# A change to a kernel

A Trainium2 kernel in Tile. Each change is traced through the code before it is run; then its result is given, and at the end why.

## The inputs

From the reference program:

~~~python
D_MODEL = 2048
BATCH = 1
SEQ = 128
DEPTH = 1
DEC_BATCH = 1
DEC_SEQ = 256
PAST_LEN = 128
GRID_W = 64
N_DIR = 2
A_W = D_MODEL // 2
B_W = D_MODEL - A_W
DK_A = 128
DV_A = 128
H_A = A_W // DV_A
DV_B = 256
DK_B = DV_B // 2
H_B = B_W // DV_B
CONV_W = 3
CHUNK = 64
FFN = 4 * D_MODEL
EPS = 1e-6
SPLIT_SIZES = (3 * A_W, A_W, N_DIR * H_A, N_DIR * H_A,
               H_B * DK_B, H_B * DK_B, B_W, B_W, N_DIR * H_B, N_DIR * H_B)
PROJ_W = sum(SPLIT_SIZES)
kernel_name = "hybrid_deltanet_mlstm_diffusion_step"
_drawn_inputs = setup_inputs
def setup_inputs(seed: int = 0) -> dict:
    key = jax.random.key(seed)
    ks = jax.random.split(key, 32)
    nrm = jax.random.normal
    d = D_MODEL
    dt = jnp.exp(jax.random.uniform(ks[17], (DEPTH, N_DIR, H_A), minval=np.log(1e-3), maxval=np.log(1e-1)))
    return {
        'x_prompt': nrm(ks[0], (BATCH, SEQ, d), jnp.float32),
        'x_sample': nrm(ks[1], (DEC_BATCH, DEC_SEQ, d), jnp.float32),
        'state_delta': 0.05 * nrm(ks[2], (DEC_BATCH, DEPTH, N_DIR, H_A, DK_A, DV_A), jnp.float32),
        'state_mlstm_C': 0.1 * nrm(ks[3], (DEC_BATCH, DEPTH, N_DIR, H_B, DK_B, DV_B), jnp.float32),
        'state_mlstm_n': 0.1 * nrm(ks[4], (DEC_BATCH, DEPTH, N_DIR, H_B, DK_B), jnp.float32),
        'state_mlstm_m': 0.5 * nrm(ks[5], (DEC_BATCH, DEPTH, N_DIR, H_B), jnp.float32),
        'c': nrm(ks[6], (DEC_BATCH, d), jnp.float32),
        'c_ctx': nrm(ks[7], (d,), jnp.float32),
        'w_ada': 0.5 * d ** -0.5 * nrm(ks[8], (DEPTH, d, 6 * d), jnp.float32),
        'b_ada': 0.01 * nrm(ks[9], (DEPTH, 6 * d), jnp.float32),
        'norm_mix_pre': 1.0 + 0.05 * nrm(ks[10], (DEPTH, d), jnp.float32),
        'norm_mix_post': 1.0 + 0.05 * nrm(ks[11], (DEPTH, d), jnp.float32),
        'norm_ffn_pre': 1.0 + 0.05 * nrm(ks[12], (DEPTH, d), jnp.float32),
        'norm_ffn_post': 1.0 + 0.05 * nrm(ks[13], (DEPTH, d), jnp.float32),
        'w_in': d ** -0.5 * nrm(ks[14], (DEPTH, d, PROJ_W), jnp.float32),
        'conv_w': CONV_W ** -0.5 * nrm(ks[15], (DEPTH, 3 * A_W, CONV_W), jnp.float32),
        'a_log': jnp.log(jax.random.uniform(ks[16], (DEPTH, N_DIR, H_A), minval=1.0, maxval=16.0)),
        'dt_bias': dt + jnp.log(-jnp.expm1(-dt)),
        'norm_a': 1.0 + 0.05 * nrm(ks[18], (DEPTH, DV_A), jnp.float32),
        'mlstm_ibias': -1.0 + 0.1 * nrm(ks[19], (DEPTH, N_DIR, H_B), jnp.float32),
        'mlstm_fbias': jax.random.uniform(ks[20], (DEPTH, N_DIR, H_B), minval=3.0, maxval=6.0),
        'norm_b': 1.0 + 0.05 * nrm(ks[21], (DEPTH, DV_B), jnp.float32),
        'w_out': d ** -0.5 * nrm(ks[22], (DEPTH, d, d), jnp.float32),
        'w_ffn1': d ** -0.5 * nrm(ks[23], (DEPTH, d, FFN), jnp.float32),
        'w_ffn2': FFN ** -0.5 * nrm(ks[24], (DEPTH, FFN, d), jnp.float32),
    }
def setup_inputs(seed=0):
    import zlib
    import numpy as np
    out = dict(_drawn_inputs(seed))
    spreads = {}
    factors = {'state_delta': 3.509,
     'state_mlstm_C': 8.0,
     'state_mlstm_n': 8.0,
     'state_mlstm_m': 8.0,
     'norm_mix_post': 3.918,
     'norm_ffn_pre': 3.9,
     'norm_ffn_post': 3.881,
     'norm_a': 5.056,
     'norm_b': 6.202}
    for name, (base, spread) in spreads.items():
        noise = np.random.default_rng([zlib.crc32(name.encode()), seed]).standard_normal(out[name].shape)
        drawn = base * np.exp(spread * noise) if base else spread * noise
        out[name] = __import__('jax').numpy.asarray(drawn.astype(out[name].dtype))
    for name, factor in factors.items():
        out[name] = (out[name] * factor).astype(out[name].dtype)
    return out
~~~

## The kernel

This version passes the check below. Parts that the changes do not touch are left out, as marked.

~~~python
import math
from contextlib import ExitStack
from types import SimpleNamespace
import numpy as np
import concourse.bacc as bacc
import concourse.bass as bass
import concourse.tile as tile
from concourse import mybir
from concourse.bass_utils import run_bass_kernel_spmd
from concourse.masks import make_identity
F32 = mybir.dt.float32
F32R = mybir.dt.float32r
ALU = mybir.AluOpType
AF = mybir.ActivationFunctionType
AX = mybir.AxisListType
PSUM = bass.MemoryType.PSUM
DRAM = bass.MemoryType.DRAM
P = 128
D = 2048
NK = D // P
NT = 3
TOK = NT * P
HA = 8
HB = 4
DVB = 256
FFN = 4 * D
EPS = 1e-6
NEG = -1e30
DKS = P ** -0.5
C_Q, C_K, C_V, C_AG = 0, 1024, 2048, 3072
C_GA = 4096
C_BQ, C_BK, C_BV, C_BO = 4128, 4640, 5152, 6176
C_GB = 7200
TSEL = ((0, 0, 128), (1, 128, 384))
def setup(S):
    nc, tc, A = S.nc, S.tc, S.A
    cp, tp = S.cp, S.tp
    c = S.c = SimpleNamespace()
    crow = tp.tile([32, P], F32, name="crow")
    nc.sync.dma_start(crow[0:16], A.c_ctx.rearrange("(k p) -> k p", p=P))
    nc.sync.dma_start(crow[16:32], A.c[0].rearrange("(k p) -> k p", p=P))
    prow = tp.tile([P, P], F32, name="prow")
    nc.sync.dma_start(prow[0:96], A.b_ada[0].rearrange("(k p) -> k p", p=P))
    nc.sync.dma_start(prow[96:112], A.norm_mix_pre[0].rearrange("(k p) -> k p", p=P))
    nc.sync.dma_start(prow[112:128], A.norm_ffn_pre[0].rearrange("(k p) -> k p", p=P))
    prow2 = tp.tile([32, P], F32, name="prow2")
    nc.sync.dma_start(prow2[0:16], A.norm_mix_post[0].rearrange("(k p) -> k p", p=P))
    nc.sync.dma_start(prow2[16:32], A.norm_ffn_post[0].rearrange("(k p) -> k p", p=P))
    c.ident = cp.tile([P, P], F32, name="ident")
    make_identity(nc, c.ident)
    c.ones = cp.tile([P, P], F32, name="ones")
    nc.vector.memset(c.ones, 1.0)
    zer = tp.tile([P, P], F32, name="zer")
    nc.vector.memset(zer, 0.0)
    c.tri, c.mneg = [], []
    for d in range(2):
        sgn = 1 if d == 0 else -1
        t = cp.tile([P, P], F32, name=f"tri{d}")
        nc.gpsimd.affine_select(out=t, in_=c.ones, compare_op=ALU.is_ge, fill=0.0, base=0,
                                pattern=[[sgn, P]], channel_multiplier=-sgn)
        c.tri.append(t)
        m = cp.tile([P, P], F32, name=f"mneg{d}")
        nc.gpsimd.affine_select(out=m, in_=zer, compare_op=ALU.is_ge, fill=NEG, base=0,
                                pattern=[[sgn, P]], channel_multiplier=-sgn)
        c.mneg.append(m)
    c.nhalf = cp.tile([P, 1], F32, name="nhalf")
    nc.vector.memset(c.nhalf, -0.5)
    c.sel = cp.tile([P, 2], F32, name="sel")
    nc.vector.tensor_reduce(c.sel, c.ident.rearrange("p (j r) -> p r j", r=32)[:, 0:2, :],
                            op=ALU.add, axis=AX.X)
    ps = S.pm.tile([P, 512], F32, tag="m", name="ps_c")
    crs = tp.tile([32, P], F32, name="crs")
    nc.scalar.activation(crs, crow, AF.Silu)
    nc.tensor.transpose(ps[:, 0:32], crs, c.ident[0:32, 0:32])
    c.scz = cp.tile([P, NK, 32], F32, name="scz")
    nc.vector.memset(c.scz, 0.0)
    for v in range(2):
        nc.vector.tensor_copy(c.scz[:, :, v], ps[:, 16 * v:16 * v + 16])
    ps = S.pm.tile([P, 512], F32, tag="m", name="ps_p")
    nc.tensor.transpose(ps[:, 0:P], prow, c.ident)
    nc.tensor.transpose(ps[:, P:P + 32], prow2, c.ident[0:32, 0:32])
    c.pcol = cp.tile([P, P + 32], F32, name="pcol")
    nc.vector.tensor_copy(c.pcol, ps[:, 0:P + 32])
    c.scol = [cp.tile([P, NK, 2], F32, name=f"scol{i}") for i in range(2)]
    c.tcol = [cp.tile([P, NK, 2], F32, name=f"tcol{i}") for i in range(2)]
    c.gcol = [cp.tile([P, 2, NK], F32, name=f"gcol{i}") for i in range(2)]
def setup2(S):
    nc, A, c, cp = S.nc, S.A, S.c, S.cp
    c.cw = cp.tile([P, 24, 3], F32, name="cw")
    nc.gpsimd.dma_start(c.cw, A.conv_w[0].rearrange("(b p) j -> p b j", p=P))
    c.na = cp.tile([P, 1], F32, name="na")
    nc.gpsimd.dma_start(c.na, A.norm_a[0].rearrange("(p o) -> p o", o=1))
    c.nb = cp.tile([P, 2], F32, name="nb")
    nc.gpsimd.dma_start(c.nb, A.norm_b[0].rearrange("(b p) -> p b", p=P))
    c.alog = cp.tile([P, 16], F32, name="alog")
    nc.gpsimd.dma_start(c.alog, A.a_log[0].rearrange("d h -> (d h)").partition_broadcast(P))
    c.gbias = cp.tile([P, 32], F32, name="gbias")
    for i, ap in enumerate((A.dt_bias, A.mlstm_fbias, A.mlstm_ibias, A.state_mlstm_m)):
        o, n = ((0, 16), (16, 8), (24, 8), (0, 8))[i]
        src = ap[0].rearrange("d h -> (d h)") if i < 3 else ap[0, 0].rearrange("d h -> (d h)")
        if i < 3:
            nc.gpsimd.dma_start(c.gbias[:, o:o + n], src.partition_broadcast(P))
        else:
            c.m0b = cp.tile([P, 8], F32, name="m0b")
            nc.gpsimd.dma_start(c.m0b, src.partition_broadcast(P))
    c.m0row = cp.tile([64, 1], F32, name="m0row")
    nc.vector.memset(c.m0row, 0.0)
    for d in range(2):
        nc.gpsimd.dma_start(c.m0row[32 * d:32 * d + 4], A.state_mlstm_m[0, 0, d].rearrange("(h o) -> h o", o=1))
    c.wgate = S.ga.tile([P, NK, 48], F32, name="wgate")
    nc.gpsimd.dma_start(c.wgate[:, :, 0:32], A.w_in[0, :, C_GA:C_GA + 32].rearrange("(k p) n -> p k n", p=P))
    nc.gpsimd.dma_start(c.wgate[:, :, 32:48], A.w_in[0, :, C_GB:C_GB + 16].rearrange("(k p) n -> p k n", p=P))
def ada_mod(S, c0):
    nc, c = S.nc, S.c
    ps = S.pm.tile([P, 512], F32, tag="m", name="ps_ada")
    for kc in range(8):
        raw = S.wp.tile([P, 2, 512], F32, tag="raw", name="raw_ada", bufs=4)
        nc.sync.dma_start(raw, S.A.w_ada[0, kc * 256:(kc + 1) * 256, c0:c0 + 512].rearrange("(k p) n -> p k n", p=P))
        for kk in range(2):
            kt = 2 * kc + kk
            j = kt % 4
            nc.tensor.matmul(ps[32 * j:32 * j + 32, :], lhsT=c.scz[:, kt, :], rhs=raw[:, kk, :],
                             start=kt < 4, stop=kt >= 12)
    row = S.wk.tile([P, 512], F32, tag="modrow", name="modrow")
    nc.scalar.copy(row, ps)
    return row
def ada_cols(S, sec, qi):
    nc, c = S.nc, S.c
    c0 = sec * D + qi * 512
    row = ada_mod(S, c0)
    ps = S.pm.tile([P, 512], F32, tag="m", name="ps_col")
    for i in range(4):
        nc.tensor.matmul(ps[:, 2 * i:2 * i + 2], lhsT=row[:, P * i:P * i + P], rhs=c.sel, start=True, stop=True)
    pv = ps[:, 0:8].rearrange("p (k v) -> p k v", v=2)
    k0 = 4 * qi
    bias = c.pcol[:, sec * 16 + k0:sec * 16 + k0 + 4].unsqueeze(2).to_broadcast([P, 4, 2])
    if sec in (0, 3):
        nc.vector.tensor_tensor(c.tcol[sec // 3][:, k0:k0 + 4, :], pv, bias, op=ALU.add)
    elif sec in (2, 5):
        tmp = S.wk.tile([P, 4, 2], F32, tag="adatmp", name="adatmp")
        nc.vector.tensor_tensor(tmp, pv, bias, op=ALU.add)
        post = c.pcol[:, P + 16 * (sec // 3) + k0:][:, 0:4].unsqueeze(2).to_broadcast([P, 4, 2])
        nc.vector.tensor_tensor(c.gcol[sec // 3][:, :, k0:k0 + 4].rearrange("p v k -> p k v"), tmp, post, op=ALU.mult)
    else:
        tmp = S.wk.tile([P, 4, 2], F32, tag="adatmp", name="adatmp")
        nc.vector.tensor_tensor(tmp, pv, bias, op=ALU.add)
        pre = c.pcol[:, 96 + 16 * (sec // 3) + k0:][:, 0:4].unsqueeze(2).to_broadcast([P, 4, 2])
        nc.vector.scalar_tensor_tensor(c.scol[sec // 3][:, k0:k0 + 4, :], in0=tmp, scalar=1.0, in1=pre,
                                       op0=ALU.add, op1=ALU.mult)
def gate_rows(S, i):
    nc, c = S.nc, S.c
    ps = S.pm.tile([P, 512], F32, tag="m", name="ps_gr")
    nc.tensor.transpose(ps[0:32, 0:P], c.gcol[i].rearrange("p v k -> p (v k)"), c.ident)
    g = S.wk.tile([32, P], F32, tag="grow", name="grow")
    nc.vector.tensor_copy(g, ps[0:32, 0:P])
    nc.gpsimd.dma_start(S.gpd[i].rearrange("v (k p) -> (v k) p", p=P), g)
def rstd_of(S, ss, n, inv, tag):
    nc = S.nc
    v = S.wk.tile([P, n], F32, tag=tag + "v", name=tag + "v")
    nc.vector.tensor_scalar(v, ss, inv, EPS, op0=ALU.mult, op1=ALU.add)
    r = S.wk.tile([P, n], F32, tag=tag + "r", name=tag + "r")
    nc.gpsimd.tensor_tensor(r, v, S.c.nhalf.to_broadcast([P, n]), op=ALU.pow)
    return r
def build_hT(S, xs, kt, which, pool, ptag):
    nc, c = S.nc, S.c
    ps = pool.tile([P, 512], F32, tag=ptag, name="ps_hT")
    for t in range(NT):
        nc.tensor.transpose(ps[:, t * P:(t + 1) * P], xs[t][:, kt * P:(kt + 1) * P], c.ident)
    h = S.wk.tile([P, TOK], F32, tag="hfull", name="hfull")
    for v, a, b in TSEL:
        nc.vector.tensor_scalar(h[:, a:b], ps[:, a:b], c.scol[which][:, kt, v:v + 1], c.tcol[which][:, kt, v:v + 1],
                                op0=ALU.mult, op1=ALU.add)
    hi, lo = S.hT(kt)
    nc.scalar.copy(hi, h)
    nc.vector.tensor_tensor(lo, h, hi.bitcast(F32), op=ALU.subtract)
def alloc_act(S):
    hh = [[S.hp.tile([P, 8, TOK], F32R, tag=f"h{a}{b}", name=f"h{a}{b}") for b in range(2)] for a in range(2)]
    return lambda kt: (hh[kt // 8][0][:, kt % 8, :], hh[kt // 8][1][:, kt % 8, :])
def wchunk(S, srcs):
    nc = S.nc
    raw = S.wp.tile([P, 2, 512], F32, tag="raw", name="raw", bufs=4)
    o = 0
    for ap in srcs:
        n = ap.shape[1]
        nc.sync.dma_start(raw[:, :, o:o + n], ap.rearrange("(k p) n -> p k n", p=P))
        o += n
    hi = S.wp.tile([P, 2, 512], F32R, tag="whi", name="whi")
    nc.scalar.copy(hi, raw)
    lo = S.wp.tile([P, 2, 512], F32R, tag="wlo", name="wlo")
    nc.vector.tensor_tensor(lo, raw, hi.bitcast(F32), op=ALU.subtract)
    return hi, lo
def gemm(S, fm, wsrc, kps, act, evac, psum=None):
    nc = S.nc
    ns = 4 if fm else 3
    psum = psum or (lambda s: S.pg.tile([P, 512], F32, tag="g", name="ps_g"))
    ps = [None] * ns
    for i, kp in enumerate(kps):
        hi, lo = wchunk(S, wsrc(kp))
        for s in range(ns):
            if ps[s] is None:
                ps[s] = psum(s)
            for kk in range(2):
                ah, al = act(2 * kp + kk)
                st = i == 0 and kk == 0
                sp = i == len(kps) - 1 and kk == 1
                if fm:
                    w = slice(s * P, s * P + P)
                    o = ps[s][:, 0:TOK]
                    nc.tensor.matmul(o, lhsT=hi[:, kk, w], rhs=al, start=st, stop=False)
                    nc.tensor.matmul(o, lhsT=hi[:, kk, w], rhs=ah, start=False, stop=False)
                    nc.tensor.matmul(o, lhsT=lo[:, kk, w], rhs=ah, start=False, stop=sp)
                else:
                    w = slice(s * P, s * P + P)
                    o = ps[s]
                    nc.tensor.matmul(o, lhsT=al[:, w], rhs=hi[:, kk, :], start=st, stop=False)
                    nc.tensor.matmul(o, lhsT=ah[:, w], rhs=hi[:, kk, :], start=False, stop=False)
                    nc.tensor.matmul(o, lhsT=ah[:, w], rhs=lo[:, kk, :], start=False, stop=sp)
            if i == len(kps) - 1:
                evac(s, ps[s])
def wcols(w, c0, n=512):
    return lambda kp: [w[kp * 256:(kp + 1) * 256, c0:c0 + n]]
def phase1(S):
    nc, tc, A, c = S.nc, S.tc, S.A, S.c
    S.hT = alloc_act(S)
    S.bqk = [S.mp.tile([P, 2, TOK], F32, tag=f"bqk{h}", name=f"bqk{h}") for h in range(HB)]
    S.vaug = [S.mp.tile([P, HB, DVB + 1], F32, tag=f"vaug{t}", name=f"vaug{t}") for t in range(NT)]
    with tc.tile_pool(name="p1", bufs=1, reuse_waits="tile") as p1:
        xs = []
        ss = p1.tile([P, NT], F32, name="ssx")
        for t in range(NT):
            x = p1.tile([P, D], F32, name=f"x{t}")
            src = A.x_prompt[0] if t == 0 else A.x_sample[0, (t - 1) * P:t * P]
            nc.scalar.dma_start(x, src)
            xs.append(x)
        for t in range(NT):
            junk = p1.tile([P, D], F32, tag="junk", name="junk", bufs=1)
            nc.scalar.activation(junk, xs[t], AF.Square, accum_out=ss[:, t:t + 1])
        r = rstd_of(S, ss, NT, 1.0 / D, "rx")
        for t in range(NT):
            nc.vector.tensor_scalar(xs[t], xs[t], r[:, t:t + 1], None, op0=ALU.mult)
        bo = [[p1.tile([P, 512], F32, name=f"bo{n}{t}") for t in range(NT)] for n in range(2)]
        w_in = A.w_in[0]
        def acc(kq, dst, src):
            if kq == 0:
                nc.scalar.copy(dst, src)
            else:
                nc.vector.tensor_tensor(dst, src, dst, op=ALU.add)
        for kq in range(4):
            ada_cols(S, 0, kq)
            ada_cols(S, 1, kq)
            for kt in range(4 * kq, 4 * kq + 4):
                build_hT(S, xs, kt, 0, S.pm, "m")
            kps = (2 * kq, 2 * kq + 1)
            for i, c0 in enumerate((C_BQ, C_BK)):
                gemm(S, True, wcols(w_in, c0), kps, S.hT,
                     lambda s, ps, i=i: acc(kq, S.bqk[s][:, i, :], ps[:, 0:TOK]))
            for n in range(2):
                gemm(S, False, wcols(w_in, C_BV + 512 * n), kps, S.hT,
                     lambda s, ps, n=n: acc(kq, S.vaug[s][:, 2 * n:2 * n + 2, 0:DVB],
                                            ps.rearrange("p (a b) -> p a b", a=2)))
            def bo_evac(s, ps, n):
                acc(kq, bo[n][s], ps)
                if kq == 3:
                    nc.scalar.activation(bo[n][s], bo[n][s], AF.Sigmoid)
                    nc.gpsimd.dma_start(S.gbd[s][:, n * 512:n * 512 + 512], bo[n][s])
            for n in range(2):
                gemm(S, False, wcols(w_in, C_BO + 512 * n), kps, S.hT, lambda s, ps, n=n: bo_evac(s, ps, n))
    for t in range(NT):
        nc.vector.memset(S.vaug[t][:, :, DVB:DVB + 1], 1.0)
def gates_proj(S):
    nc, c = S.nc, S.c
    ps = S.pm.tile([P, 512], F32, tag="m", name="ps_gates")
    for t in range(NT):
        for kt in range(NK):
            for i, a in enumerate(S.hT(kt)):
                nc.tensor.matmul(ps[:, 48 * t:48 * t + 48], lhsT=a[:, t * P:(t + 1) * P].bitcast(F32),
                                 rhs=c.wgate[:, kt, :], start=kt == 0 and i == 0, stop=kt == NK - 1 and i == 1)
    gt = S.ga.tile([P, NT, 48], F32, name="gt")
    nc.vector.tensor_copy(gt, ps[:, 0:144].rearrange("p (t n) -> p t n", t=NT))
    return gt
def gates(S, gt):
    nc, c, gp = S.nc, S.c, S.gp
    G = S.G = SimpleNamespace()
    T = lambda n, name: gp.tile([P, NT, n], F32, name=name)
    X = lambda n, name: S.ga.tile([P, NT, n], F32, name=name)
    z = X(24, "gz")
    bc = lambda ap, n: ap.unsqueeze(1).to_broadcast([P, NT, n])
    nc.vector.tensor_tensor(z[:, :, 0:16], gt[:, :, 0:16], bc(c.gbias[:, 0:16], 16), op=ALU.add)
    nc.vector.tensor_tensor(z[:, :, 16:24], gt[:, :, 40:48], bc(c.gbias[:, 16:24], 8), op=ALU.add)
# ... lines 290 to 296 left out
    ea = S.ga.tile([P, 16], F32, name="gea")
# ... lines 298 to 316 left out
    ps = S.pm.tile([P, 512], F32, tag="m", name="ps_cum")
# ... lines 318 to 332 left out
    B = X(8, "bcum")
# ... lines 334 to 340 left out
    G.apad = S.ga.tile([P, NT, 64], F32, name="apad")
# ... lines 342 to 345 left out
    ps = S.pm.tile([P, 512], F32, tag="m", name="ps_arow")
    for t in range(NT):
        nc.tensor.matmul(ps[0:64, t * P:(t + 1) * P], lhsT=G.apad[:, t, :], rhs=c.ident, start=True, stop=True)
    arow = S.ga.tile([64, TOK], F32, name="arow")
    nc.vector.tensor_copy(arow, ps[0:64, 0:TOK])
    mrow = S.ga.tile([64, TOK], F32, name="mrow")
# ... lines 352 to 361 left out
    G.nmrow = S.ga.tile([64, TOK], F32, name="nmrow")
    nc.vector.tensor_scalar(G.nmrow, mrow, -1.0, None, op0=ALU.mult)
    ps = S.pm.tile([P, 512], F32, tag="m", name="ps_mcol")
# ... lines 365 to 372 left out
    mtp = S.ga.tile([P, 8], F32, name="mtp")
# ... lines 374 to 380 left out
def mlstm_head(S, h):
    nc, c, G, wk = S.nc, S.c, S.G, S.ml
    qT, kT = S.bqk[h][:, 0, :], S.bqk[h][:, 1, :]
    cn = wk.tile([P, 2, DVB + 1], F32, tag="cn", name="cn")
# ... lines 385 to 387 left out
    qk = wk.tile([P, 5, P], F32, tag="qk", name="qk")
    p0 = S.pm.tile([P, 512], F32, tag="m", name="ps_qk0")
# ... lines 390 to 392 left out
    kn = wk.tile([P, P], F32, tag="kn", name="kn")
    nc.vector.tensor_copy(kn, p0[:, P:2 * P])
    p1 = S.pm.tile([P, 512], F32, tag="m", name="ps_qk1")
# ... lines 396 to 400 left out
    for d in range(2):
        col = 32 * d + h
        dh = 4 * d + h
        pb = S.pm.tile([P, 512], F32, tag="m", name="ps_nm")
        nc.tensor.matmul(pb[:, 0:TOK], lhsT=c.ident[0:64, col:col + 1].to_broadcast([64, P]), rhs=G.nmrow,
                         start=True, stop=True)
        E = wk.tile([P, 4, P], F32, tag="E", name="E")
# ... lines 408 to 414 left out
        eM = wk.tile([P, 2, P], F32, tag="eM", name="eM")
        nc.scalar.activation(eM, pb[:, P:TOK].rearrange("p (a b) -> p a b", a=2), AF.Exp, bias=c.m0b[:, dh:dh + 1])
        last = P - 1 if d == 0 else 0
        ksc = wk.tile([P, 1], F32, tag="ksc", name="ksc")
# ... lines 419 to 425 left out
        qs = wk.tile([P, 2, P], F32, tag="qs", name="qs")
        nc.vector.scalar_tensor_tensor(qs, in0=qT[:, P:TOK].rearrange("p (a b) -> p a b", a=2), scalar=DKS, in1=eM,
                                       op0=ALU.mult, op1=ALU.mult)
        ks = wk.tile([P, P], F32, tag="ks", name="ks")
        nc.vector.tensor_scalar(ks, kn, ksc, None, op0=ALU.mult)
        pc = S.pm.tile([P, 512], F32, tag="m", name="ps_cn")
        nc.tensor.matmul(pc[:, 0:DVB + 1], lhsT=ks, rhs=S.vaug[0][:, h, :], start=True, stop=True)
        cf = wk.tile([P, DVB + 1], F32, tag="cf", name="cf")
# ... lines 434 to 436 left out
        for it in range(NT):
            pn = S.pm.tile([P, 512], F32, tag="m", name="ps_num")
# ... lines 439 to 447 left out
            den = wk.tile([P, 1], F32, tag="den", name="den", bufs=3)
# ... lines 449 to 456 left out
    ss = wk.tile([P, NT], F32, tag="mss", name="mss")
    for t in range(NT):
        junk = wk.tile([P, DVB], F32, tag="mjunk", name="mjunk")
        nc.scalar.activation(junk, hs[t], AF.Square, accum_out=ss[:, t:t + 1])
    r = rstd_of(S, ss, NT, 1.0 / DVB, "rm")
    gb = wk.tile([P, NT, DVB], F32, tag="gb", name="gb")
# ... lines 463 to 466 left out
def split_T(S, tiles, ncol, dst):
    nc, c = S.nc, S.c
    ps = S.pm.tile([P, 512], F32, tag="m", name="ps_yT")
    for t in range(NT):
        nc.tensor.transpose(ps[:, t * P:(t + 1) * P], tiles[t], c.ident)
    hi, lo = dst
    nc.scalar.activation(hi, ps[:, 0:TOK], AF.Copy, scale=ncol)
    nc.vector.scalar_tensor_tensor(lo, in0=ps[:, 0:TOK], scalar=ncol, in1=hi.bitcast(F32),
                                   op0=ALU.mult, op1=ALU.subtract)
def conv_silu(S, ps, blk, dst):
    nc, c = S.nc, S.c
    w = lambda j: c.cw[:, blk, j:j + 1]
    tmp = S.dl.tile([P, TOK], F32, tag="cv", name="cv")
    nc.scalar.activation(tmp, ps[:, 0:TOK], AF.Copy, scale=w(1))
# ... lines 481 to 491 left out
def delta_static(S):
    nc, dl = S.nc, S.dl
    S.Tm = [dl.tile([P, 6, P], F32, name=f"Tm{d}", bufs=1) for d in range(2)]
    S.Nc = dl.tile([P, 6, 64], F32, name="Nc", bufs=1)
    for t in S.Tm + [S.Nc]:
        nc.gpsimd.memset(t, 0.0)
def delta_qk(S, q):
    w_in = S.A.w_in[0]
    sl = S.dl.tile([P, 4, TOK], F32, tag="slq", name="slq", bufs=2)
    gemm(S, True, lambda kp: [w_in[kp * 256:(kp + 1) * 256, o + 256 * q:o + 256 * q + 256] for o in (C_Q, C_K)],
         range(8), S.hT, lambda s, ps: conv_silu(S, ps, 8 * (s // 2) + 2 * q + s % 2, sl[:, s, :]))
    return sl
def delta_v(S, q):
    sl = [S.dl.tile([P, 2, TOK], F32, tag="slv", name="slv", bufs=2) for _ in range(2)]
    gemm(S, True, wcols(S.A.w_in[0], C_V + 256 * q), range(8), S.hT,
         lambda s, ps: conv_silu(S, ps, 16 + 2 * q + s, sl[s // 2][:, s % 2, :]))
    return sl
def delta_quarter(S, q, sqk, sv):
    nc, c, G, dl = S.nc, S.c, S.G, S.dl
    pt = lambda nm: S.pm.tile([P, 512], F32, tag="m", name=nm)
    qT = [sqk[:, h, :] for h in range(2)]
    kT = [sqk[:, 2 + h, :] for h in range(2)]
    col = lambda g, d, t, h: g[:, t, 8 * d + 2 * q + h:8 * d + 2 * q + h + 1]
    ps = pt("ps_ss")
    for i in range(4):
        sq = dl.tile([P, TOK], F32, tag="sq", name="sq")
# ... lines 518 to 521 left out
    ss = dl.tile([P, 12], F32, tag="ss", name="ss")
    nc.vector.tensor_scalar(ss, ps[:, 0:12], EPS, None, op0=ALU.add)
    pw = dl.tile([P, 12], F32, tag="pw", name="pw")
# ... lines 525 to 527 left out
    nk = dl.tile([P, 6], F32, tag="nk", name="nk")
    nc.vector.tensor_tensor(nk, ss[:, 6:12], pw[:, 6:12], op=ALU.mult)
    nc.vector.tensor_tensor(pw[:, 6:12], pw[:, 6:12], pw[:, 6:12], op=ALU.mult)
    w = dl.tile([P, 2, 2, NT], F32, tag="w", name="w")
    wn = dl.tile([P, 2, 2, NT], F32, tag="wn", name="wn")
# ... lines 533 to 536 left out
    Am = [dl.tile([P, 6, P], F32, tag=f"Am{d}", name=f"Am{d}", bufs=1) for d in range(2)]
    at = [[None, None] for _ in range(2)]
    qe = [[None, None] for _ in range(2)]
    for h in range(2):
# ... lines 541 to 545 left out
        for d in range(2):
# ... lines 547 to 550 left out
            DT = dl.tile([P, NT, P], F32, tag="DT", name="DT")
# ... lines 552 to 555 left out
            eg = dl.tile([P, 2 * P], F32, tag="eg", name="eg")
# ... lines 557 to 560 left out
            at[h][d] = S.da.tile([P, NT, P], F32, tag="at", name="at", bufs=4)
            nc.vector.tensor_tensor(at[h][d], pP[:, 0:TOK].rearrange("p (t n) -> p t n", t=NT), DT, op=ALU.mult)
            qe[h][d] = dl.tile([P, 2 * P], F32, tag="qe", name="qe", bufs=4)
            nc.gpsimd.tensor_tensor(qe[h][d], qT[h][:, P:TOK], eg, op=ALU.mult)
    vn, kd = [], [[[None] * NT, [None] * NT] for _ in range(2)]
    for h in range(2):
# ... lines 567 to 571 left out
        v = S.da.tile([P, NT, P], F32, tag="vn", name="vn", bufs=2)
# ... lines 573 to 575 left out
        for d in range(2):
            for t in (0, 1 + d):
                k = S.da.tile([P, P], F32, tag="kd", name="kd", bufs=8)
# ... lines 579 to 581 left out
    dA = [dr.tile([P, 6, 32], F32, tag=f"dA{d}", name=f"dA{d}") for d in range(2)]
    dX = dr.tile([48, 32, 32], F32, tag="dX", name="dX")
    tA = dl.tile([P, 6, 32], F32, tag="tA", name="tA", bufs=1)
    X = dl.tile([48, 32, 32], F32, tag="X", name="X", bufs=1)
# ... lines 586 to 595 left out
    tmp = dl.tile([48, 256], F32, tag="Xt", name="Xt", bufs=1)
# ... lines 597 to 605 left out
    Nd = [dl.tile([P, 6, 32], F32, tag=f"Nd{d}", name=f"Nd{d}", bufs=1) for d in range(2)]
# ... lines 607 to 610 left out
    for b in range(4):
# ... lines 612 to 614 left out
        nc.gpsimd.tensor_copy(Nc[bb, :, 32 * (b % 2):32 * (b % 2) + 32], Nd[b // 2][bb])
    sl = lambda o, n=32: slice(o, o + n)
    v6 = lambda ps, n: ps[:, 0:6 * n].rearrange("p (u c) -> p u c", u=6)
    pw_ = pt("ps_w32")
    W = v6(pw_, 32)
# ... lines 620 to 624 left out
    Ws = dl.tile([P, 6, 32], F32, tag="Ws", name="Ws")
# ... lines 626 to 643 left out
    W = v6(pt("ps_w64"), 64)
    for u in range(6):
        nc.tensor.matmul(W[hi, u, :], lhsT=Am[0][lo, u, hi], rhs=Nc[lo, u, :], start=True, stop=True)
        nc.tensor.matmul(W[lo, u, :], lhsT=Am[1][hi, u, lo], rhs=Nc[hi, u, :], start=True, stop=True)
    W64 = dl.tile([P, 6, 64], F32, tag="W64", name="W64", bufs=1)
    nc.vector.tensor_copy(W64, W)
    T = v6(pt("ps_t64"), 64)
    for u in range(6):
        nc.tensor.matmul(T[lo, u, :], lhsT=W64[hi, u, :], rhs=Tm[0][hi, u, hi], start=True, stop=True)
        nc.tensor.matmul(T[hi, u, :], lhsT=W64[lo, u, :], rhs=Tm[1][lo, u, lo], start=True, stop=True)
    nc.vector.tensor_copy(Tm[0][lo, :, hi], T[lo])
    nc.scalar.copy(Tm[1][hi, :, lo], T[hi])
    for h in range(2):
        hh = 2 * q + h
        S0 = [S.da.tile([P, P], F32, tag="S0", name="S0", bufs=4) for _ in range(2)]
        for d in range(2):
            nc.gpsimd.dma_start(S0[d], S.A.state_delta[0, 0, d, hh])
        vv = [[None] * NT, [None] * NT]
        Sin = [[None] * NT, [None] * NT]
        for step in range(3):
            for d in range(2):
                t = (0, 1 + d, 2 - d)[step]
                tt = slice(t * P, (t + 1) * P)
                if step == 0:
                    r = vn[h][:, t, :]
                else:
                    if step == 1:
                        Sin[d][t] = S0[d]
                    pk = pt("ps_ks")
                    nc.tensor.matmul(pk[:, 0:P], lhsT=kT[h][:, tt], rhs=Sin[d][t], start=True, stop=True)
                    r = S.da.tile([P, P], F32, tag="r", name="r")
                    nc.vector.scalar_tensor_tensor(r, in0=pk[:, 0:P], scalar=col(G.negc, d, t, h), in1=vn[h][:, t, :],
                                                   op0=ALU.mult, op1=ALU.add)
                pz = pt("ps_z")
                nc.tensor.matmul(pz[:, 0:P], lhsT=S.Tm[d][:, 3 * h + t, :], rhs=r, start=True, stop=True)
                v = S.da.tile([P, P], F32, tag="vv", name="vv", bufs=6)
                nc.scalar.activation(v, pz[:, 0:P], AF.Copy, scale=w[:, d, h, t:t + 1])
                vv[d][t] = v
                if step < 2:
                    pS = pt("ps_S")
                    nc.tensor.matmul(pS[:, 0:P], lhsT=kd[h][d][t], rhs=v, start=True, stop=True)
                    Sn = S.da.tile([P, P], F32, tag="Sn", name="Sn", bufs=4)
                    if step == 0:
                        nc.scalar.copy(Sn, pS[:, 0:P])
                        nc.gpsimd.dma_start(S.O.delta[0, 0, d, hh], Sn)
                    else:
                        nc.vector.scalar_tensor_tensor(Sn, in0=S0[d], scalar=col(G.egl, d, t, h), in1=pS[:, 0:P],
                                                       op0=ALU.mult, op1=ALU.add)
                        Sin[d][2 - d] = Sn
        for t in range(NT):
            po = pt("ps_o")
            ops = []
            for d in range(2):
                if t > 0:
                    ops.append((qe[h][d][:, (t - 1) * P:t * P], Sin[d][t]))
                ops.append((at[h][d][:, t, :], vv[d][t]))
            for n, (l, r) in enumerate(ops):
                nc.tensor.matmul(po[:, 0:P], lhsT=l, rhs=r, start=n == 0, stop=n == len(ops) - 1)
            nc.vector.tensor_copy(S.yA[t][:, hh * P:(hh + 1) * P], po[:, 0:P])
            junk = S.da.tile([P, P], F32, tag="ojunk", name="ojunk")
            nc.scalar.activation(junk, po[:, 0:P], AF.Square, accum_out=S.ssA[:, hh, t:t + 1])
    rv = S.rq[:, 2 * q:2 * q + 2, :]
    f = S.da.tile([P, 2, NT], F32, tag="f", name="f")
    nc.vector.tensor_tensor(f, rv, rv, op=ALU.mult)
    nc.vector.tensor_tensor(f, f, S.ssA[:, 2 * q:2 * q + 2, :], op=ALU.mult)
    r = rstd_of(S, f.rearrange("p h t -> p (h t)"), 6, 1.0 / P, "rd")
    nc.vector.tensor_tensor(S.fA[:, 2 * q:2 * q + 2, :], r.rearrange("p (h t) -> p h t", h=2), rv, op=ALU.mult)
def ag_block(S, n):
    nc, c = S.nc, S.c
    ga = [None] * NT
    def evac(s, ps):
        ga[s] = S.da.tile([P, 512], F32, tag="ga", name="ga", bufs=3)
        nc.scalar.activation(ga[s], ps, AF.Silu)
    gemm(S, False, wcols(S.A.w_in[0], C_AG + 512 * n), range(8), S.hT, evac)
    return ga
def yA_finish(S, n, ga):
    nc, c = S.nc, S.c
    for i in range(4):
        h = 4 * n + i
        hs = slice(h * P, (h + 1) * P)
        for t in range(NT):
            nc.vector.scalar_tensor_tensor(S.yA[t][:, hs], in0=S.yA[t][:, hs], scalar=S.fA[:, h, t:t + 1],
                                           in1=ga[t][:, i * P:(i + 1) * P], op0=ALU.mult, op1=ALU.mult)
        split_T(S, [S.yA[t][:, hs] for t in range(NT)], c.na, S.yT(h))
def mid(S):
    nc, tc, A, c = S.nc, S.tc, S.A, S.c
    S.x1 = [S.fp.tile([P, D], F32, name=f"x1_{t}") for t in range(NT)]
    mp = S.fp
    gp1 = [mp.tile([P, D], F32, tag=("ah", "al")[v], name=f"gp1_{v}", bufs=2) for v in range(2)]
    for v in range(2):
        nc.gpsimd.dma_start(gp1[v], S.gpd[0][v].partition_broadcast(P))
    xr = [mp.tile([P, D], F32, tag=f"y2_{t}", name=f"xr{t}") for t in range(NT)]
    for t in range(NT):
        nc.gpsimd.dma_start(xr[t], A.x_prompt[0] if t == 0 else A.x_sample[0, (t - 1) * P:t * P])
    ss = mp.tile([P, NT, 4], F32, name="ssm")
    def evac(s, ps, n):
        nc.vector.tensor_copy(S.x1[s][:, n * 512:n * 512 + 512], ps)
        junk = mp.tile([P, 512], F32, tag="fj", name="midj", bufs=2)
        nc.scalar.activation(junk, ps, AF.Square, accum_out=ss[:, s, n:n + 1])
    kps = [4, 5, 6, 7, 0, 1, 2, 3]
    for n in range(4):
        gemm(S, False, wcols(A.w_out[0], n * 512), kps, S.yT, lambda s, ps, n=n: evac(s, ps, n))
        if n > 0:
            ada_cols(S, 5, n - 1)
    ada_cols(S, 5, 3)
    gate_rows(S, 1)
    S.hT = alloc_act(S)
    ss2 = mp.tile([P, NT, 2], F32, name="ss2")
    for t in range(NT):
        v = 0 if t == 0 else 1
        s1 = S.wk.tile([P, 1], F32, tag="s1", name="s1")
        nc.vector.tensor_reduce(s1, ss[:, t, :], op=ALU.add, axis=AX.X)
        r = rstd_of(S, s1, 1, 1.0 / D, "r1")
        x1 = S.x1[t]
        for k in range(2):
            cs = slice(k * 1024, (k + 1) * 1024)
            nc.vector.scalar_tensor_tensor(x1[:, cs], in0=x1[:, cs], scalar=r, in1=gp1[v][:, cs],
                                           op0=ALU.mult, op1=ALU.mult)
            eng = nc.vector if k == 0 else nc.gpsimd
            eng.tensor_tensor(x1[:, cs], x1[:, cs], xr[t][:, cs], op=ALU.add)
            nc.scalar.activation(xr[t][:, cs], x1[:, cs], AF.Square, accum_out=ss2[:, t, k:k + 1])
        s2 = S.wk.tile([P, 1], F32, tag="s1", name="s2")
        nc.vector.tensor_reduce(s2, ss2[:, t, :], op=ALU.add, axis=AX.X)
        r = rstd_of(S, s2, 1, 1.0 / D, "r2")
        for k in range(2):
            cs = slice(k * 1024, (k + 1) * 1024)
            nc.scalar.activation(xr[t][:, cs], x1[:, cs], AF.Copy, scale=r)
    for kt in range(NK):
        build_hT(S, xr, kt, 1, S.pm, "m")
def ffn(S):
    nc, tc, A, c = S.nc, S.tc, S.A, S.c
    fp = S.fp
    y2 = [fp.tile([P, D], F32, tag=f"y2_{t}", name=f"y2_{t}") for t in range(NT)]
    w1, w2 = A.w_ffn1[0], A.w_ffn2[0]
    NC = FFN // 1024
    psum8 = [lambda s: S.pg.tile([P, 512], F32, tag="g", name="ps_f"),
             lambda s: S.pm.tile([P, 512], F32, tag="m", name="ps_f")]
    act = {}
    cnt = [0]
    def pick():
        cnt[0] += 1
        return psum8[cnt[0] % 2]
    def up(ch):
        hi = fp.tile([P, 8, TOK], F32R, tag="ah", name="ah", bufs=2)
        lo = fp.tile([P, 8, TOK], F32R, tag="al", name="al", bufs=2)
        def evac(s, ps, b):
            i = 4 * b + s
            rl = fp.tile([P, TOK], F32, tag="rl", name="rl", bufs=3)
            nc.scalar.activation(rl, ps[:, 0:TOK], AF.Relu)
            nc.scalar.activation(hi[:, i, :], rl, AF.Square)
            nc.gpsimd.tensor_tensor(rl, rl, rl, op=ALU.mult)
            nc.vector.tensor_tensor(lo[:, i, :], rl, hi[:, i, :].bitcast(F32), op=ALU.subtract)
        for b in range(2):
            gemm(S, True, wcols(w1, ch * 1024 + b * 512), range(8), S.hT, lambda s, ps, b=b: evac(s, ps, b), pick())
        act[ch] = lambda kt: (hi[:, kt, :], lo[:, kt, :])
    ss = fp.tile([P, NT, 4], F32, name="ssf")
    def down(ch):
        def evac(s, ps, n):
            dst = y2[s][:, n * 512:n * 512 + 512]
            if ch == 0:
                nc.scalar.copy(dst, ps)
            else:
                nc.vector.tensor_tensor(dst, ps, dst, op=ALU.add)
            if ch == NC - 1:
                junk = fp.tile([P, 512], F32, tag="fj", name="fj", bufs=2)
                nc.scalar.activation(junk, dst, AF.Square, accum_out=ss[:, s, n:n + 1])
        for n in range(4):
            gemm(S, False, lambda kp, n=n: [w2[ch * 1024 + kp * 256:ch * 1024 + (kp + 1) * 256, n * 512:n * 512 + 512]],
                 range(4), act[ch], lambda s, ps, n=n: evac(s, ps, n), pick())
    up(0)
    for ch in range(NC):
        if ch + 1 < NC:
            up(ch + 1)
        down(ch)
    return y2, ss
def final(S, y2, ss):
    nc, A, c = S.nc, S.A, S.c
    gp2 = []
    for v in range(2):
        g = S.fp.tile([P, D], F32, tag="ah" if v == 0 else "al", name=f"gp2_{v}", bufs=2)
        nc.gpsimd.dma_start(g, S.gpd[1][v].partition_broadcast(P))
        gp2.append(g)
    for t in range(NT):
        v = 0 if t == 0 else 1
        s1 = S.wk.tile([P, 1], F32, tag="s1", name="s1f")
        nc.vector.tensor_reduce(s1, ss[:, t, :], op=ALU.add, axis=AX.X)
        r = rstd_of(S, s1, 1, 1.0 / D, "r1")
        dst = S.O.yp[0] if t == 0 else S.O.ys[0, (t - 1) * P:t * P]
        for k in range(4):
            cs = slice(k * 512, (k + 1) * 512)
            nc.vector.scalar_tensor_tensor(y2[t][:, cs], in0=y2[t][:, cs], scalar=r, in1=gp2[v][:, cs],
                                           op0=ALU.mult, op1=ALU.mult)
            eng = nc.vector if k % 2 else nc.gpsimd
            eng.tensor_tensor(y2[t][:, cs], y2[t][:, cs], S.x1[t][:, cs], op=ALU.add)
            nc.sync.dma_start(dst[:, cs], y2[t][:, cs])
def body(tc, A, O):
    with ExitStack() as ctx:
        nc = tc.nc
        S = SimpleNamespace(nc=nc, tc=tc, A=A, O=O)
        ent = ctx.enter_context
        sub = lambda st, nm, bufs=1: st.enter_context(tc.tile_pool(name=nm, bufs=bufs, reuse_waits="tile"))
        S.cp = ent(tc.tile_pool(name="cp", bufs=1))
        S.hp = ent(tc.tile_pool(name="hp", bufs=1))
        S.wp = ent(tc.tile_pool(name="wp", bufs=2))
        S.wk = ent(tc.tile_pool(name="wk", bufs=2))
        S.dr = ent(tc.tile_pool(name="dr", bufs=2, space=DRAM))
        S.drp = ent(tc.tile_pool(name="drp", bufs=1, space=DRAM))
        S.pg = ent(tc.tile_pool(name="pg", bufs=4, space=PSUM))
        S.pm = ent(tc.tile_pool(name="pm", bufs=4, space=PSUM))
        S.gpd = [S.drp.tile([2, D], F32, name=f"gpd{i}") for i in range(2)]
        S.gbd = [S.drp.tile([P, 1024], F32, name=f"gbd{t}") for t in range(NT)]
        with ExitStack() as mx:
            S.gp = sub(mx, "gp")
            S.yB = [S.gp.tile([P, 1024], F32, name=f"yB{t}") for t in range(NT)]
            S.rq, S.ssA, S.fA = [S.gp.tile([P, 8, NT], F32, name=n) for n in ("rq", "ssA", "fA")]
            with ExitStack() as ms:
                S.mp = sub(ms, "mp")
                S.ga = sub(ms, "ga")
                with tc.tile_pool(name="tp", bufs=1, reuse_waits="tile") as S.tp:
                    setup(S)
                phase1(S)
                setup2(S)
                gates(S, gates_proj(S))
                S.ml = sub(ms, "ml", 2)
                for h in range(HB):
                    mlstm_head(S, h)
            S.da = sub(mx, "da", 2)
            S.dl = sub(mx, "dl", 2)
            S.yA = [S.da.tile([P, 1024], F32, name=f"yA{t}", bufs=1) for t in range(NT)]
            delta_static(S)
            sq0 = delta_qk(S, 0)
            v01 = delta_v(S, 0)
            delta_quarter(S, 0, sq0, v01[0])
            ada_cols(S, 2, 0)
            sq1 = delta_qk(S, 1)
            delta_quarter(S, 1, sq1, v01[1])
            ada_cols(S, 2, 1)
            sq2 = delta_qk(S, 2)
            ada_cols(S, 2, 2)
            v23 = delta_v(S, 2)
            delta_quarter(S, 2, sq2, v23[0])
            ada_cols(S, 2, 3)
            gate_rows(S, 0)
            sq3 = delta_qk(S, 3)
            delta_quarter(S, 3, sq3, v23[1])
            for i in range(4):
                ada_cols(S, 3, i)
            g0 = ag_block(S, 0)
            for i in range(4):
                ada_cols(S, 4, i)
            g1 = ag_block(S, 1)
            yy = [[S.hp.tile([P, 8, TOK], F32R, tag=f"h{a}{b}", name=f"y{a}{b}") for b in range(2)] for a in range(2)]
            S.yT = lambda kt: [yy[1 - kt // 8][b][:, kt % 8, :] for b in range(2)]
            for k in range(8):
                split_T(S, [S.yB[t][:, k * P:(k + 1) * P] for t in range(NT)], S.c.nb[:, k % 2:k % 2 + 1], S.yT(8 + k))
            yA_finish(S, 0, g0)
            yA_finish(S, 1, g1)
        S.fp = ent(tc.tile_pool(name="fp", bufs=1, reuse_waits="tile"))
        mid(S)
        y2, ss = ffn(S)
        final(S, y2, ss)
NAMES = ("x_prompt", "x_sample", "state_delta", "state_mlstm_C", "state_mlstm_n", "state_mlstm_m", "c", "c_ctx",
         "w_ada", "b_ada", "norm_mix_pre", "norm_mix_post", "norm_ffn_pre", "norm_ffn_post", "w_in", "conv_w",
         "a_log", "dt_bias", "norm_a", "mlstm_ibias", "mlstm_fbias", "norm_b", "w_out", "w_ffn1", "w_ffn2")
OUTS = (("yp", (1, P, D)), ("ys", (1, 2 * P, D)), ("delta", (1, 1, 2, HA, P, P)), ("C", (1, 1, 2, HB, P, DVB)),
        ("n", (1, 1, 2, HB, P)), ("m", (1, 1, 2, HB)))
def kernel(**inputs):
    nc = bacc.Bacc("TRN2", target_bir_lowering=False, num_devices=1)
    arrays = {n: np.ascontiguousarray(inputs[n]) for n in NAMES}
    A = SimpleNamespace(**{n: nc.dram_tensor(n, arrays[n].shape, F32, kind="ExternalInput").ap() for n in NAMES})
    O = SimpleNamespace(**{n: nc.dram_tensor("out_" + n, s, F32, kind="ExternalOutput").ap() for n, s in OUTS})
    with tile.TileContext(nc, schedule_with_timeline_sim=True) as tc:
        body(tc, A, O)
    nc.finalize()
    res = run_bass_kernel_spmd(nc, [arrays], core_ids=[0])
    return tuple(res.results[0]["out_" + n] for n, _ in OUTS)
~~~

## The check

Each version is built for the chip and then run in the instruction-level simulator with its race detector on. The run must end, and the outputs must be finite and agree with the reference within bounds. A version can fail by a data race, a semaphore race, a deadlock, NaN or inf, wrong values, a read of memory that it has not written, or a refusal by the build. The simulator fills memory that was never written with NaN and refuses most reads of bytes that still belong to an earlier tile. Tile gives a tile its slot at its first write; tiles of one tag take their slots in the order in which the code first writes them, while other ready work may be reordered; a deadlock over slots is found when the kernel is built.

## Change 1, to the kernel above

~~~diff
--- before.py
+++ after.py
@@ -112,7 +112,7 @@
     nc.gpsimd.dma_start(c.wgate[:, :, 32:48], A.w_in[0, :, C_GB:C_GB + 16].rearrange("(k p) n -> p k n", p=P))
 def ada_mod(S, c0):
     nc, c = S.nc, S.c
-    ps = S.pm.tile([P, 512], F32, tag="m", name="ps_ada")
+    ps = S.pa.tile([P, 512], F32, tag="a", name="ps_ada")
     for kc in range(8):
         raw = S.wp.tile([P, 2, 512], F32, tag="raw", name="raw_ada", bufs=4)
         nc.sync.dma_start(raw, S.A.w_ada[0, kc * 256:(kc + 1) * 256, c0:c0 + 512].rearrange("(k p) n -> p k n", p=P))
@@ -128,7 +128,7 @@
     nc, c = S.nc, S.c
     c0 = sec * D + qi * 512
     row = ada_mod(S, c0)
-    ps = S.pm.tile([P, 512], F32, tag="m", name="ps_col")
+    ps = S.pa.tile([P, 512], F32, tag="a", name="ps_col")
     for i in range(4):
         nc.tensor.matmul(ps[:, 2 * i:2 * i + 2], lhsT=row[:, P * i:P * i + P], rhs=c.sel, start=True, stop=True)
     pv = ps[:, 0:8].rearrange("p (k v) -> p k v", v=2)
@@ -149,7 +149,7 @@
                                        op0=ALU.add, op1=ALU.mult)
 def gate_rows(S, i):
     nc, c = S.nc, S.c
-    ps = S.pm.tile([P, 512], F32, tag="m", name="ps_gr")
+    ps = S.pa.tile([P, 512], F32, tag="a", name="ps_gr")
     nc.tensor.transpose(ps[0:32, 0:P], c.gcol[i].rearrange("p v k -> p (v k)"), c.ident)
     g = S.wk.tile([32, P], F32, tag="grow", name="grow")
     nc.vector.tensor_copy(g, ps[0:32, 0:P])
@@ -849,7 +849,8 @@
         S.dr = ent(tc.tile_pool(name="dr", bufs=2, space=DRAM))
         S.drp = ent(tc.tile_pool(name="drp", bufs=1, space=DRAM))
         S.pg = ent(tc.tile_pool(name="pg", bufs=4, space=PSUM))
-        S.pm = ent(tc.tile_pool(name="pm", bufs=4, space=PSUM))
+        S.pm = ent(tc.tile_pool(name="pm", bufs=3, space=PSUM))
+        S.pa = ent(tc.tile_pool(name="pa", bufs=1, space=PSUM))
         S.gpd = [S.drp.tile([2, D], F32, name=f"gpd{i}") for i in range(2)]
         S.gbd = [S.drp.tile([P, 1024], F32, name=f"gbd{t}") for t in range(NT)]
         with ExitStack() as mx:
~~~

### Trace

1. The diff, hunk by hunk.
 - `ada_mod`: `ps_ada` moves from `S.pm` tag "m" to `S.pa` tag "a"; one 2 KiB bank.
 - `ada_cols`: `ps_col` moves the same way.
 - `gate_rows`: `ps_gr` moves the same way.
 - `body`: `pm` drops from `bufs=4` to `bufs=3`, and a new PSUM pool `pa` has `bufs=1`. No SBUF tile, index or shape changes.

2. Do the banks fit? `[P, 512]` in F32 is 512 × 4 = 2048 bytes, one bank. `pg` 4 + `pm` 3 + `pa` 1 = 8 banks, and the Trainium skill gives PSUM eight banks per partition. The sum is exact, so the space closes.

3. Does the single slot of tag "a" lock up inside `ada_cols`? `ps_ada` is written by 16 matmuls and read once by `nc.scalar.copy(row, ps)`. `ps_col` is first written by `nc.tensor.matmul(ps[:, 2 * i:2 * i + 2], lhsT=row[...], ...)`, which needs `row`, which needs that copy. After the copy `ps_ada` has no reader left, so its slot is free when `ps_col` needs it. `ps_col` is then read by one vector instruction and nothing later needs it. The next call's `ps_ada` waits only on that instruction. `gate_rows` writes `ps_gr` and copies it to `g`. All of them live one at a time, so the slot causes overlap loss only.

4. Is the name present before use? `S.pa` is entered in `body` before `setup` and `phase1`; the first `ada_cols(S, 0, 0)` is in `phase1`. The operands are the same PSUM shapes as before, with TensorE writing and ScalarE or VectorE reading. In `ada_mod`, `start=kt < 4` starts each 32-partition quadrant `j` once, and the bank still has no other live tile. Closed.

5. Who else holds tag "m", now with three slots? Single-tile users such as `build_hT`, `split_T` and `gates_proj` need one at a time. In the delta step chain, `pk`, `pz` and `pS` are each drained by a vector or scalar instruction. Parts of `mlstm_head` and `delta_quarter` are left out, so their peak is not settled here.

6. The remaining user is `ffn`: `psum8` has `lambda s: S.pm.tile([P, 512], F32, tag="m", name="ps_f")` as entry 1. `pick` does `cnt[0] += 1` first and returns `psum8[cnt[0] % 2]`. The first call is in `up(0)` with b = 0: cnt becomes 1, so this gemm takes `S.pm`. It passes `fm=True`, hence `ns = 4`, and `range(8)`.

7. Running that gemm by hand. At i = 0, `hi, lo = wchunk(...)` fills one slot each of "whi" and "wlo". Then s = 0, 1, 2 each create a tile at `if ps[s] is None` and take the three slots of "m". At s = 3 a fourth tile is first written by the matmul with `st` true. It needs one of the three slots released.

8. When does s = 0 release? `evac(s, ps[s])` runs only under `i == len(kps) - 1`, that is i = 7, and `sp` is true only at i = 7 with kk = 1. All four tiles therefore accumulate over eight weight chunks, and none is read before i = 7.

9. Could reordering let s = 0..2 run ahead to i = 7 and free a slot? The s = 3 matmuls of i = 0 still have to read `hi` and `lo` of chunk 0. `S.wp` has `bufs=2`, and "whi" and "wlo" take that default. Chunk 1 fits in the second slot; chunk 2 needs the slot of chunk 0, which is held by the unissued s = 3 matmuls. A middle trip, i = 4, and the last, i = 7, lie beyond that point. The cycle is: s = 3 at i = 0 waits for the release of s = 0, that waits for chunk 7, that waits through chunk 2 for the release of chunk 0, and that waits for s = 3 at i = 0. No order of the ready work breaks it.

10. Does the freed bank help? `pa` is a separate pool with tag "a", and the lambda asks only `S.pm` for tag "m". An idle `pa` slot cannot serve it. The `pg` entry still has four slots, so only odd values of cnt are affected. `down` with `fm=False` has `ns = 3`, which would fit.

11. Weighing: the bank sum, the single `pa` slot and the name all hold. The four-accumulator gemm over three slots is a certain cycle on every schedule, reached in `up(0)` if nothing in the omitted lines stalls earlier, and a slot cycle is found when the kernel is built. The forecast is a deadlock over the slots of tag "m".

Verdict before the run: it deadlocks (chance of passing: 2 in 100).

### Result

The version deadlocked.

~~~text
DeadlockException: Deadlock detected!
Tile whi_9044 (needed by I-9045, InstTensorCopy from kernel.py::188) is waiting for a slot of tag 'whi' (without tag= or offset=, a tile's tag is its name) of pool 'wp' (bufs=2); all of that tag's slots are held by whi_8980, whi_9014.
Tile raw_9162 (needed by I-9163, InstDMACopy from kernel.py::185) is waiting for a slot of tag 'raw' (without tag= or offset=, a tile's tag is its name) of pool 'wp' (bufs=4); all of that tag's slots are held by raw_9042, raw_9072, raw_9102, raw_9132.
Tile ps_f_9005 (needed by I-9006, InstMatmult from kernel.py::209) is waiting for a slot of tag 'm' of pool 'pm' (bufs=3); all of that tag's slots are held by ps_f_8984, ps_f_8991, ps_f_8998.
If the tiles on a line above must be live at the same time, raise bufs= for their tag or give some of them another tag.
  line 916, in kernel: with tile.TileContext(nc, schedule_with_timeline_sim=True) as tc:
~~~

## Trying a fix

Steps 7 to 9 found this: `ps_f_9005` is the fourth accumulator, `ps_f_8984`, `ps_f_8991` and `ps_f_8998` hold tag 'm', and `whi_9044` is chunk 2 behind `whi_8980` and `whi_9014`. A repair can supply a fourth bank; by `ffn`, that of `S.pa` is idle.

~~~diff
--- before.py
+++ after.py
@@ -778,5 +778,6 @@
     NC = FFN // 1024
     psum8 = [lambda s: S.pg.tile([P, 512], F32, tag="g", name="ps_f"),
-             lambda s: S.pm.tile([P, 512], F32, tag="m", name="ps_f")]
+             lambda s: S.pm.tile([P, 512], F32, tag="m", name="ps_f") if s < 3 else
+             S.pa.tile([P, 512], F32, tag="a", name="ps_f")]
     act = {}
     cnt = [0]
~~~

The `ns = 4` gemm now takes three slots of "m" and one of "a", so chunk 0 is fully read and released. `down` has s below 3 and stays in `S.pm`. The last `ada_cols` and `gate_rows` calls precede `ffn` and need none of its results, so no new cycle arises. The bank total stays 8. Omitted lines carry a small risk, but the message lists no earlier tile waiting. Chance of passing: 95 in 100.

The patched version passed the check.

The run confirms that three slots of "m" plus the slot of "a" carry the build and the check through; the version was not run on a chip. The patch cures the fault and keeps the separate pool of change 1. The printed code shows no other place to mend.

## Why change 1 failed

The deciding rule comes from the code and the message: tiles that must be live together may not outnumber the slots that their allocator can reach. A gemm with `fm` true keeps four accumulators live until its last chunk. In the kernel before change 1, `bufs=4` on `pm` protected the same lambda.

On a chip. The build stops while the instructions are being ordered, so no program exists and nothing reaches a chip.

The trace in hindsight. The forecast was right. Steps 7 to 9 decided it, and they hold. Recounted: 4 + 3 + 1 = 8 banks, cnt 1 selects `psum8[1]`, `range(8)` gives eight chunks, and `down` has `ns = 3`. Step 5 left the peak of "m" in `mlstm_head` and `delta_quarter` open because lines are left out. The patched version keeps `pm` at three and `pa` at one throughout, so that doubt and the single `pa` slot of step 3 are settled for this build. Step 10 is right that the lambda of the failing version cannot reach the idle `pa` slot; the patched version names it for s = 3. Step 9's silence about "raw" does not alter the cycle.

To carry over. When a change lowers a pool's `bufs`, in PSUM or in SBUF, look for every user of each tag that takes its slots from it, including lambdas passed as allocators, and compare the tiles each loop must keep live before its first release with the new slot count. Where they outnumber it, ask as step 9 does whether another tag's slots stop the work from running ahead to that release.
